# A change to a kernel

A Trainium2 kernel in raw Bass. Each change is traced through the code before it is run; then its result is given, and at the end why.

## The inputs

From the reference program:

~~~python
D_MODEL = 1024
BATCH = 1
SEQ = 512
DEPTH = 1
CONV_DIM = D_MODEL
CONV_KERNEL = 31
SSM_EXPAND = 2
SSM_DIM = SSM_EXPAND * D_MODEL
SSM_HEAD_DIM = 64
SSM_HEADS = SSM_DIM // SSM_HEAD_DIM
SSM_GROUPS = 4
SSM_STATE = 128
SSM_CONV = 4
SSM_CHUNK = 128
SSM_BC = 2 * SSM_GROUPS * SSM_STATE
FFN_DIM = 2816
FFN_CONV = 3
DN_ALPHA = (2 * DEPTH) ** 0.25
DN_BETA = (8 * DEPTH) ** -0.25
LN_EPS = 1e-5
RMS_EPS = 1e-5
IN_SIZES = (2 * CONV_DIM, SSM_DIM, SSM_DIM + SSM_BC, SSM_HEADS, D_MODEL, D_MODEL)
IN_DIM = sum(IN_SIZES)
DEPTH_2 = 2
N_META = 16
MIX_WIDTH = D_MODEL
ATTN_WIDTH = MIX_WIDTH // 2
CONV_WIDTH = MIX_WIDTH - ATTN_WIDTH
HEAD_DIM = 64
N_Q_HEADS = ATTN_WIDTH // HEAD_DIM
N_KV_HEADS = 2
GROUP = N_Q_HEADS // N_KV_HEADS
KV_WIDTH = N_KV_HEADS * HEAD_DIM
CONV_GROUPS = 8
CONV_K = 3
WINDOW = 128
BLOCK = 128
LEAD_PAD = BLOCK - N_META
ROPE_THETA = 500000.0
ROT_DIM = HEAD_DIM // 4
D_FF = 4 * D_MODEL
IN_WIDTH = ATTN_WIDTH + 2 * KV_WIDTH + 3 * CONV_WIDTH
def setup_inputs(seed=0):
    out = dict(first_inputs(seed))
    for name, value in second_inputs(seed + 1).items():
        if name != "x":
            out[name + "_2"] = value
    return out
def setup_inputs(seed=0):
    import zlib
    import numpy as np
    out = dict(_drawn_inputs(seed))
    spreads = {}
    factors = {'conv_dw_b': 4.177,
     'conv_ln_g': 3.74,
     'conv_ln_b': 7.72,
     'ssm_conv_b': 6.191,
     'ssm_d': 6.994,
     'ssm_norm_w': 3.715,
     'ffn_dw_b': 6.411,
     'sinks_2': 8.0}
    for name, (base, spread) in spreads.items():
        noise = np.random.default_rng([zlib.crc32(name.encode()), seed]).standard_normal(out[name].shape)
        drawn = base * np.exp(spread * noise) if base else spread * noise
        out[name] = __import__('jax').numpy.asarray(drawn.astype(out[name].dtype))
    for name, factor in factors.items():
        out[name] = (out[name] * factor).astype(out[name].dtype)
    return out
~~~

## The kernel

This version passes the check below. Parts that the changes do not touch are left out, as marked.

~~~python
import math
from contextlib import ExitStack
import numpy as np
import concourse.bass as bass
from concourse import mybir
F32 = mybir.dt.float32
F32R = mybir.dt.float32r
ALU = mybir.AluOpType
ACT = mybir.ActivationFunctionType
AX_X = mybir.AxisListType.X
P = 128
D = 1024
KD = D // P
# ... lines 14 to 16 left out
GROUPS, STATE, CHUNK = 4, 128, 128
CHUNKS = T // CHUNK
GH = HEADS // GROUPS
GP = GH // 2
XBC = SSM + 2 * GROUPS * STATE
XT, BT0, CT0, XBCT = SSM // P, SSM // P, SSM // P + GROUPS, XBC // P
# ... lines 23 to 29 stand in the diff
FFN = 2816
FT = FFN // P
ALPHA = 2.0 ** 0.25
LAYERS = 2
# ... lines 34 to 36 left out
L = T + META
# ... lines 38 to 48 left out
UNIT = 16 * P
class Stage:
    def __init__(self, name, u0, first_tiles, n, nm, nk):
        self.name, self.u0, self.z0, self.n, self.nm, self.nk = name, u0, first_tiles, n, nm, nk
    def slot(self, s):
        return (self.u0 + s) % 2
    def used(self, i, s):
        return (self.u0 + s) // 2 + i
def make_plan(device=False):
    plan, u, z = {}, 0, 0
    ahead = [("dt", 1, 1, KD), ("glu0", 1, 2, KD), ("xbc", XBCT // 2, 2, KD), ("z_glu", 4 * GROUPS - 1, 2, KD)]
    first = ahead if device else [("dt", 1, 1, KD), ("xbc", XBCT // 2, 2, KD), ("z_glu", 4 * GROUPS, 2, KD)]
    first += [("gate_b", KD // 2, 2, KD), ("ssm_out", KD, 1, XT), ("gate_a", KD // 2, 2, KD),
# ... lines 62 to 65 left out
    for name, n, nm, nk in first + [(f"{a}_{l}", n, nm, nk) for l in range(LAYERS) for a, n, nm, nk in layer]:
        plan[name] = Stage(name, u, z, n, nm, nk)
# ... lines 68 to 70 left out
PLAN, UNITS = make_plan()
WORK, _ = make_plan(True)
def _source():
    glu, z = [PLAN["z_glu"].u0 + 2 * j + j % 2 for j in range(KD)], [PLAN["z_glu"].u0 + 2 * j + 1 - j % 2 for j in range(KD)]
    order = [0, glu[0], *range(1, PLAN["z_glu"].u0)]
    for g in range(GROUPS):
        order += [glu[2 * g + 1], z[2 * g], z[2 * g + 1], *glu[2 * g + 2:2 * g + 3]]
    order += range(len(order), UNITS)
# ... lines 79 to 84 stand in the diff
    for name, n in [("ln_in_g", KD), ("ln_in_b", KD), ("conv_w", KD * TAPS), ("conv_b", KD), ("conv_ln_g", KD),
                    ("conv_ln_b", KD), ("ssm_w", XBCT * 4), ("ssm_b", XBCT), ("ssm_d", XT), ("ssm_norm", XT),
                    ("ln1_g", KD), ("ln1_b", KD), ("ffn_w", 2 * FT * 3), ("ffn_b", 2 * FT), ("ln2_g", KD),
# ... lines 88 to 95 left out
CONST1 = {"ident": 0, "ones": 128, "causal": 256, "last": 384}
# ... lines 97 to 99 left out
def build(nc, xT, metaT, wstream, cols_d, heads_d, const1_d, const2_d, acs_d, outT):
    ctx = ExitStack()
    with ctx:
        sems = {}
        def sem(name):
            sems[name] = ctx.enter_context(nc.semaphore(name))
            return sems[name]
        top = [1280]
        def fixed(name, n, dt=F32):
            at = top[0]
            top[0] += 4 * n + (-4 * n) % 256
            return nc.alloc_sbuf_tensor_at(name, [P, n], dt, offset=at)
# ... lines 112 to 117 stand in the diff
        ahi = fixed("ahi", KD * L, F32R)
        alo = fixed("alo", KD * L, F32R)
        mu, std, rstd = (nc.alloc_sbuf_tensor_at(name, [P, L], F32, offset=top[0] + 4 * L * j)
                         for j, name in enumerate(("mu", "std", "rstd")))
        R = top[0] + 12 * L + (-12 * L) % 256
        R_END = 228200 // 32 * 32
        def at(name, off, n, dt=F32, parts=P):
            assert R + off + 4 * n <= R_END, (name, R + off + 4 * n - R_END)
            return nc.alloc_sbuf_tensor_at(name, [parts, n], dt, offset=R + off)
        TB = 4 * T
# ... lines 128 to 143 left out
        dt_raw = at("dt_raw", ssd0, T, parts=32)
        acs_rows = at("acs_rows", ssd0 + TB, T, parts=32)
        a_diag = at("a_diag", ssd0 + 2 * TB, HEADS, parts=32)
        dtt = [at(f"dtt{s}", ssd0 + 3 * TB + 4 * P * s, P) for s in range(7)]
        heads = at("heads", ssd0 + 31 * TB, 8, parts=32)
# ... lines 149 to 169 left out
        gb = at("gb", ssd0 + 8 * TB, KD * T)
# ... lines 171 to 180 left out
        assert (2 * FT + 4 + KD) * TB <= H0
# ... lines 182 to 210 left out
        ya = at("ya", s0 + 5 * LB, 4 * L)
        rstd_sq = mu
        spare = [((e - 8 * UNIT) // 256 * 256, (e - 4 * UNIT) // 256 * 256) for e in ((KD + FFH) * LB, (KD + 2 * FFH) * LB)]
# ... lines 214 to 219 stand in the diff
            return PS[0:parts, b * 512 + off:b * 512 + off + n]
        def wide(b):
            return PS[:, b * 512:(b + 2) * 512].rearrange("p (a c) -> p a c", a=2)[:, :, 0:HALF]
        class Span:
            def __init__(self, meta):
                self.first, self.n, self.parts = (0, L, 2) if meta else (META, T, 1)
                self.width = self.n // self.parts
            def of(self, t, k):
                return t[:, k * L + self.first:(k + 1) * L]
            def half(self, t, k, h, stride=L):
                c = k * stride + self.first * (stride == L) + h * self.n // 2
# ... lines 231 to 233 left out
            def fit(self, ap):
                return split2(ap) if self.parts == 2 else ap
            def psum(self, b):
# ... lines 237 to 242 stand in the diff
                return stage.slot(u % 2) * 4
            if stage.nm == 1:
                return 4 + 2 * (u % 2)
            return 4 * ((u + stage.n // 2 - 1) % 2) if stage.nk == KD and stage.name[0] == "o" else 4 * (u % 2)
# ... lines 247 to 268 left out
        causal, last_row = const1[:, 256:384], const1[:, 384:512]
        const_in, params_in, meta_in, const2_in = sem("const_in"), sem("params_in"), sem("meta_in"), sem("const2_in")
        glu_lo = sem("glu0_half_lo")
# ... lines 272 to 277 stand in the diff
        turn = {"pool": sem("turn_pool")}
        class Counter:
            def __init__(self, s, base=0):
                self.sem, self.base = s, base
        def norm_sems(name, what="pe act dve hi lo"):
            return {a: sem(f"{name}_{a}") for a in what.split()}
        def after(eng, counter, value):
            eng.wait_ge(counter.sem, value + counter.base)
# ... lines 286 to 339 left out
        def hold(eng, s, value, who):
            if isinstance(s, Counter):
                s, value = s.sem, value + s.base
            if isinstance(value, int):
                assert value >= 0
                if value > 0:
                    eng.wait_ge(s, value)
            else:
                eng.wait_ge(s, value)
                eng.sem_inc(turn[who])
        def units(stage, body, first=0, end=None):
            for u in range(first, stage.n if end is None else end):
                body(u // 2, u % 2)
        @block.sync
        def _(sp):
            for j in range(X_PARTS):
                c = slice(j * KD // X_PARTS * T, (j + 1) * KD // X_PARTS * T)
# ... lines 357 to 366 stand in the diff
                                 ).then_inc(raw_in[s], 16)
            for u in range(UNITS // 2 * 2, UNITS):
                sp.wait_ge(lo_ready, u - 1)
                sp.dma_start(raw[u % 2][:, :], wstream[u]).then_inc(raw_in[u % 2], 16)
            last = span_of(LAYERS - 1)
            for h in range(2):
                for k in range(KD):
                    if pool_adds(h, k):
                        sp.wait_ge(yg_ok, XT + h * KD + k + 1)
                    else:
                        after(sp, layers[-1]["n_mpost"]["dve"], h * KD + k + 1)
                    sp.dma_start(outT[:, k, h * T // 2:(h + 1) * T // 2], last.half(hres, k, h)).then_inc(out_done, 16)
            sp.wait_ge(out_done, 32 * KD)
        @block.gpsimd
        def _(pool):
            def low(u):
                pool.wait_ge(hi_ready, u + 1)
                pool.wait_ge(lo_ready, u)
                nc.gpsimd.tensor_tensor(wlo[u % 2][:, :], raw[u % 2][:, :], whi[u % 2][:, :].bitcast(F32),
                                        ALU.subtract).then_inc(lo_ready, 1)
            half = slice(0, KD * P)
            pool.wait_ge(raw_in[1], 16)
# ... lines 389 to 392 left out
            pool.wait_ge(hi_ready, 1)
            nc.gpsimd.tensor_tensor(dt_block(wlo[0]), dt_block(raw[0]), dt_block(whi[0]).bitcast(F32), ALU.subtract
                                    ).then_inc(lo_ready, 1)
            half = slice(KD * P, UNIT)
            pool.wait_ge(hi_ready, 2)
            nc.gpsimd.tensor_tensor(wlo[1][:, half], raw[1][:, half], whi[1][:, half].bitcast(F32), ALU.subtract
                                    ).then_inc(lo_ready, 1)
            with pool.Fori(0, GROUPS) as g:
                def gated(j):
                    hold(pool, y_ok, g * GP + (j + 1), "pool")
                    hold(pool, zs_ok, 2 * g + (j // 2 + 1), "pool")
                    t = cut(xbc, g * (GP * T) + j * T, T)
# ... lines 405 to 410 stand in the diff
                    after(pool, n["sq"], k + 1)
                    nc.gpsimd.drain()
# ... lines 413 to 417 left out
            last = span_of(LAYERS - 1)
            for h in range(2):
                for k in range(KD if h == 0 else POOL_ADDS):
                    after(pool, layers[-1]["n_mpost"]["dve"], h * KD + k + 1)
                    r = last.half(hres, k, h)
                    nc.gpsimd.tensor_tensor(r, r, last.half(zres, k, h), ALU.add).then_inc(yg_ok, 1)
        @block.tensor
        def _(pe):
            def passes(out, w, blk, hi, lo, first, last):
                wh, wl = (t[:, blk * P:(blk + 1) * P] for t in w)
                n = len(out)
                for o, h in zip(out, hi):
                    nc.tensor.matmul(o, wh, h, start=first, stop=False)
                for o, h in zip(out, lo):
                    nc.tensor.matmul(o, wh, h, start=False, stop=False)
                for j in range(n):
# ... lines 434 to 448 stand in the diff
            def half_tile(stage, w, u, m, h, ks, hi, lo, span, stride, done=None):
                for k in ks:
                    mm = passes([bank(split_banks(stage, span, u) + 2 * m + h, span.n // 2)], w, m * stage.nk + k,
                                [span.half(hi, k, h, stride)], [span.half(lo, k, h, stride)], k == 0, k == stage.nk - 1)
                if done is not None:
                    mm.then_inc(done, 1)
            def linear(stage, hi, lo, width, parts=1, ready=None, together=0, hooks=None, amid=None,
                       end=None, stride=None, first=0, begun=0, behind=0):
                hooks, amid, end = hooks or {}, amid or {}, end or stage.n
                all_k = range(stage.nk)
                def unit(i, s):
                    claim(stage, i, s)
# ... lines 461 to 467 stand in the diff
                        for s in units:
                            for m in range(stage.nm):
                                tile(stage, hi, lo, width, parts, s, m, [k], None, stride, first)
                straight = max([2 if ready else 0] + [u + 1 for u in (*hooks, *amid)])
                straight = min(straight + straight % 2, end)
                for u in range(begun, straight):
                    i, s = u // 2, u % 2
                    if ready and u == 0:
# ... lines 476 to 479 left out
                        early((0,), range(together, behind or stage.nk))
                        if behind:
                            claim(stage, 0, 1)
                        for k in range(behind, stage.nk if behind else 0):
                            early((0,), [k])
                            early((1,), [k - behind])
                    elif (together or behind) and u == 1:
                        for m in range(stage.nm):
                            tile(stage, hi, lo, width, parts, 1, m, range(together or stage.nk - behind, stage.nk), None,
                                 stride, first)
# ... lines 490 to 563 left out
            def first_units(stage, w, n, span, amid):
                for h in range(2):
                    both = range(KD - 3 if h else KD if w[1] is not w2[stage.slot(1)] else 0)
                    orders = [(k, (0, 1)) for k in both] + [(k, (u,)) for u in range(2) for k in range(len(both), KD)]
                    for step, (k, us) in enumerate(orders):
                        after(pe, n["lo"], h * KD + k + 1)
                        for u in us:
                            if h == 0 and k == 0:
                                pe.wait_ge(lo_ready, stage.u0 + u + 1)
# ... lines 573 to 586 left out
            def unscaled(n, stage, span=every, end=None):
# ... lines 588 to 591 left out
                linear2(stage, ahi, alo, span, normed(n), 4, {1: sums}, {2: lambda: after(pe, n["std"], 1)}, end,
                        stride=L, first=span.first)
# ... lines 594 to 622 left out
            pe.wait_ge(lo_ready, 1)
            for k in range(KD):
                after(pe, n_in["lo"], k + 1)
                mm = dt_tile(k)
                if k == KD - 1:
                    mm.then_inc(unit_done, 1)
                tile(WORK["glu0"], ahi, alo, T, 1, 0, 0, [k])
            pe.wait_ge(lo_ready, 2)
# ... lines 631 to 654 left out
                tile(WORK["gate_b"], ahi, alo, T, 1, 0, m, range(KD), 4 + 2 * WORK["gate_b"].slot(0))
# ... lines 656 to 753 left out
            linear(WORK["ssm_out"], yn_hi, yn_lo, T, ready=lambda k: pe.wait_ge(ylo_ok, k + 1), behind=XT // 2)
# ... lines 755 to 764 left out
            for i in range(KD // 2):
                for t in range(2):
                    hold(pe, psum_free[0], (stage.u0 + 1) // 2 + 2 * i + (t - 1), "pe")
                    for s in range(2):
# ... lines 769 to 778 left out
                        mm.then_inc(unit_done, 1)
            shifted_rows(n_2, r2_ok, res2, sums_2)
            spin(11, 6)
            for l, y in enumerate(layers):
# ... lines 783 to 793 left out
                def part(u, m, ks=range(KD)):
                    if m == 0 and ks[0] == 0:
                        i, s = (u - 1) // 2, (u - 1) % 2
                        pe.wait_ge(lo_ready, stage.u0 + u + 1)
# ... lines 798 to 902 left out
                for h in range(2):
                    for u in (2, 3):
# ... lines 905 to 907 left out
                        for m in range(2):
                            half_tile(stage, w2[slot], u, m, h, range(KD), ahi, alo, span, L,
                                      (unit_done if m else tile0_done) if h else layer_sems["half_done"])
# ... lines 911 to 916 left out
                for h in range(2):
                    if h:
                        linear2(WORK[f"up{h}_{l}"], ahi, alo, span, stride=L, first=span.first)
# ... lines 920 to 923 left out
                sums_at = stage.slot(0) * 4 + 2 if span.parts == 2 else 1
                for h in range(2):
                    for u in (KD - 2, KD - 1):
# ... lines 927 to 929 left out
                        for ks in (range(FFH // 2), range(FFH // 2, FFH)):
                            half_tile(stage, w2[slot], u, 0, h, ks, f2hi, f2lo, span, span.n,
                                      (unit_done if h else layer_sems["half_done"]) if ks[0] else None)
                            if h and u == KD - 2 and ks[0] == 0:
# ... lines 934 to 937 left out
        def _(act):
# ... lines 939 to 941 left out
            def split_next(stage, i, s):
                if isinstance(i, int) and stage.u0 + 2 * i + s + 2 >= UNITS:
                    hold(act, unit_done, stage.u0 + s + 2 * i + 1, "act")
# ... lines 945 to 951 stand in the diff
                    split_next(stage, i, s)
                    body(i, s, stage.slot(s))
                units(stage, unit, first, end)
# ... lines 955 to 962 left out
            def ln_std(n, pe_odd=True):
                after(act, n["pe"], 1 + KD if pe_odd else 2)
                nc.scalar.activation(std[:, 0:P], bank(6, P), ACT.Sqrt, bias=col("eps5", 0), scale=1.0 / D
                                     ).then_inc(n["act"].sem, 1)
            def carried(n, dst, tiles=range(FIRST, KD)):
                for k in tiles:
                    c = slice(k * T, (k + 1) * T)
                    nc.scalar.activation(dst[:, c], alo[:, c].bitcast(F32), ACT.Copy, scale=ALPHA).then_inc(n["hi"].sem, 1)
# ... lines 971 to 979 left out
            def shifted_copies(n):
                after(act, n["pe"], 5)
                nc.scalar.activation(rstd[:, 0:T], bank(5), ACT.Copy).then_inc(n["act"].sem, 1)
                after(act, n["dve"], OFF)
                nc.scalar.activation(mu[:, 0:T], bank(4), ACT.Copy).then_inc(n["act"].sem, 1)
            def ln_out(n, src, g, b, func, dst, hi, tiles=range(KD), pe_odd=True, count=None):
                for k in tiles:
                    after(act, n["dve"], (summed(pe_odd) + 1 if count is None else count) + k + 1)
                    nc.scalar.activation(dst(k), src[:, k * T:(k + 1) * T], func, bias=col(b, k), scale=col(g, k))
                    if hi is not None:
                        drain()
                        nc.scalar.activation(hi[:, k * T:(k + 1) * T], dst(k), ACT.Copy).then_inc(n["hi"].sem, 1)
                    else:
# ... lines 993 to 1003 stand in the diff
                nc.scalar.activation(span.cols(sq3[q % 2], h), src, ACT.Square).then_inc(n["sq"].sem, 1)
            def root_half(n, nk, h, b, span):
                after(act, n["pe"], h + 1)
                nc.scalar.activation(span.cols(std, h), bank(b, span.n // 2), ACT.Sqrt, bias=col("eps6", 0),
                                     scale=1.0 / (nk * P)).then_inc(n["std"].sem, 1)
            def fold_half(post, n, g, k, h, span):
                after(act, post["dve"], h * KD + k + 1)
                nc.scalar.activation(span.half(ahi, k, h), span.half(hres, k, h), ACT.Copy, scale=col(g, k)
                                     ).then_inc(n["hi"].sem, 1)
# ... lines 1013 to 1017 left out
            def root(n, nk, b, span=every):
                after(act, n["pe"], 1)
                nc.scalar.activation(span.fit(std[:, 0:span.n]), span.psum(b), ACT.Sqrt, bias=col("eps6", 0),
                                     scale=1.0 / (nk * P)).then_inc(n["std"].sem, 1)
            def fold(n, g, k, span=every):
                t = span.of(hres, k)
                nc.scalar.activation(span.of(ahi, k), t, ACT.Copy, scale=col(g, k)).then_inc(n["hi"].sem, 1)
# ... lines 1025 to 1033 left out
            act.wait_ge(raw_in[0], 16)
            nc.scalar.activation(dt_block(whi[0]), dt_block(raw[0]), ACT.Copy).then_inc(hi_ready, 1)
            act.wait_ge(raw_in[1], 16)
            nc.scalar.activation(whi[1][:, KD * P:UNIT], raw[1][:, KD * P:UNIT], ACT.Copy).then_inc(hi_ready, 1)
# ... lines 1038 to 1045 left out
            def dt_exponential():
# ... lines 1047 to 1050 left out
                nc.scalar.activation(dtt[1][:, :], dtt[0][:, :], ACT.Exp, scale=-1.0).then_inc(dt_exp, 1)
                nc.scalar.activation(a_diag[:, :], const1[0:32, 0:32], ACT.Copy, scale=heads[:, 2:3]).then_inc(dt_exp, 1)
            stage = WORK["xbc"]
            def xbc_unit(i, s, slot):
                for m in range(2):
                    k = 4 * i + (2 * s + m)
                    nc.scalar.activation(cut(xbc, 2048 * i + (2 * s + m) * T, T), bank(2 * slot + m), ACT.Identity,
                                         bias=col("ssm_b", k), scale=col("ssm_w", 4 * k + 3)).then_inc(conv4_acc, 1)
# ... lines 1059 to 1069 left out
            nc.scalar.activation(acs_rows[:, :], bank(6, parts=32), ACT.Copy).then_inc(acs_out, 1)
            nc.scalar.activation(tok[:, 0:128], bank(4, P, P), ACT.Copy).then_inc(acs_out, 1)
# ... lines 1072 to 1083 left out
            def x_copy(g, j):
                nc.scalar.activation(x_slot[j % 2][:, :], cut(xbc, g * (GP * T) + j * T, T), ACT.Copy).then_inc(x_ok, 1)
            def group_start(g):
                nc.scalar.activation(b_slot[:, :], cut(xbc, g * T + BT0 * T, T), ACT.Copy).then_inc(b_ok, 1)
# ... lines 1088 to 1098 left out
            for g in range(GROUPS):
# ... lines 1100 to 1119 left out
                def head(q):
# ... lines 1121 to 1128 left out
                    for c in range(CHUNKS):
                        cs = slice(c * CHUNK, (c + 1) * CHUNK)
# ... lines 1131 to 1139 left out
                def bt_copy():
                    hold(act, bt_ps, g + 1, "act")
                    hold(act, st_ps, g, "act")
                    nc.scalar.activation(bt_sb[:, 0:384], bank(2, 384), ACT.Copy).then_inc(bt_ok, 1)
# ... lines 1144 to 1157 left out
                nc.scalar.activation(rstd[:, 0:1], ident[:, 0:1], ACT.Exp, scale=0.0)
# ... lines 1159 to 1175 left out
                    glu_unit(3)
            for s in range(2):
                act.wait_ge(acs_in[s], 16 * (HEADS // 2 + 1))
# ... lines 1179 to 1184 stand in the diff
                    o = nc.scalar.activation(dst[:, (2 * u + m) * T:(2 * u + m + 1) * T], bank(b + 2 * slot + m), ACT.Sigmoid)
                o.then_inc(psum_free[slot], 1)
            def y_high(tiles):
                for k in tiles:
                    act.wait_ge(y_normed, k + 1)
                    nc.scalar.activation(yn_hi[:, k * T:(k + 1) * T], xbc[:, k * T:(k + 1) * T], ACT.Copy
                                         ).then_inc(yhi_ok, 1)
            stage = WORK["gate_b"]
# ... lines 1193 to 1196 left out
            act.wait_ge(ss_ps, 1)
            nc.scalar.activation(rst[:, :], bank(4), ACT.Sqrt, bias=col("eps5", 0), scale=1.0 / (GP * P)
                                 ).then_inc(ss_std, 1)
# ... lines 1200 to 1214 stand in the diff
            gate(stage, 1, ga)
            ln_squares(n_conv, vout, pe_odd=False)
            gate(stage, 2, ga)
# ... lines 1218 to 1223 left out
            sigmoids(stage, 3, ga)
            def mix_unit(i, s, slot):
                for m in range(2):
                    hold(act, mix_ok, 4 * i + (2 * s + m + 1), "act")
                    c = 2048 * i + (2 * s + m) * T
                    nc.scalar.activation(cut(mixhi, c, T), cut(gb, c, T), ACT.Copy).then_inc(mixhi_ok, 1)
            evacuate(WORK["conv_out"], mix_unit)
# ... lines 1231 to 1242 left out
            def up_unit(i, s, slot):
                for m in range(2):
                    k = 2 * i + (s + m * FT)
                    hold(act, flo_ok, 2 * i, "act")
                    nc.scalar.activation(fg[s][m][:, :], bank(2 * slot + m), ACT.Identity, bias=col("ffn_b", k),
                                         scale=col("ffn_w", 3 * k + 2)).then_inc(fa_ok, 1)
# ... lines 1249 to 1251 left out
                nc.scalar.activation(cut(fhi, 2 * T * i + s * T, T), fg[s][1][:, :], ACT.Copy).then_inc(fhi_ok, 1)
# ... lines 1253 to 1257 left out
            last = stage_d.n - 1
# ... lines 1259 to 1271 left out
            for l, y in enumerate(layers):
# ... lines 1273 to 1277 left out
                for u in range(3):
# ... lines 1279 to 1282 left out
                    act.wait_ge(unit_done, stage.u0 + u + 1)
# ... lines 1284 to 1313 left out
                def token_rms(b):
# ... lines 1315 to 1318 left out
                    nc.scalar.activation(small[:, 48 + b:49 + b], small[:, 48 + b:49 + b], ACT.Sqrt, bias=col("eps6", 0),
                                         scale=1.0 / 512).then_inc(y["astd_ok"].sem, 1)
                def turned_y(b):
                    after(act, y["yt_ps"], b - n0 // 2 + 1)
                    t0_, skip = max(b * WIN - LEAD, 0), LEAD if b == 0 else 0
                    for j in range(4):
                        o = nc.scalar.activation(ya[:, j * L + t0_:j * L + t0_ + WIN - skip],
                                                 bank(far if b == NB - 1 else far + 3, WIN - skip, j * P + skip), ACT.Copy,
                                                 scale=col(f"attn_g_{l}", j))
# ... lines 1328 to 1357 left out
                for k in range(4):
                    nc.scalar.activation(span.of(ahi, k), span.of(ya, k), ACT.Copy
                                         ).then_inc(y["n_attn"]["hi"].sem, 1)
                for k in range(4):
                    after(act, y["n_conv"]["dve"], k + 1)
                    nc.scalar.activation(ahi[:, (4 + k) * L:(5 + k) * L], nv[k % 2][:, :], ACT.Copy
                                         ).then_inc(y["n_conv"]["hi"].sem, 1)
# ... lines 1365 to 1371 left out
                def out_half(u, h, m):
# ... lines 1373 to 1376 left out
                    else:
                        act.wait_ge(unit_done, stage.u0 + u + 1)
# ... lines 1379 to 1410 left out
                for h in range(2):
# ... lines 1412 to 1424 left out
                    def first_relus(s):
                        act.wait_ge(unit_done, stage.u0 + s + 1)
# ... lines 1427 to 1490 left out
        def _(dve):
            drain = nc.vector.drain
            v = nc.vector
            def low(s, n, after_pool=None):
                hold(dve, hi_ready, n + 1, "dve")
                if after_pool is not None:
                    dve.wait_ge(lo_ready, after_pool)
                v.tensor_tensor(wlo[s][:, :], raw[s][:, :], whi[s][:, :].bitcast(F32), ALU.subtract
                                ).then_inc(lo_ready, 1)
            def low_at(u, after_pool=False):
                low(u % 2, u, u if after_pool else None)
            def low_next(stage, i, s):
                low(stage.slot(s), 2 * i + (stage.u0 + s + 2))
            def tap(acc, ps, w, sh, n=T):
                return v.scalar_tensor_tensor(acc[:, sh:n], ps[:, 0:n - sh], w, acc[:, sh:n], ALU.mult, ALU.add)
            def layer_norm(n, src, hi, lo, each=None, pe_odd=True, units=(), late=None):
# ... lines 1507 to 1524 left out
                def act_low(k):
# ... lines 1526 to 1529 left out
                    v.tensor_tensor(lo[:, c], src[:, c], hi[:, c].bitcast(F32), ALU.subtract).then_inc(n["lo"].sem, 1)
# ... lines 1531 to 1565 left out
            def shifted_norm(n, src, lo, each, rows, copied):
# ... lines 1567 to 1589 left out
                def act_low(k):
                    after(dve, n["hi"], FIRST + k + 1)
                    c = slice(k * T, (k + 1) * T)
                    v.tensor_tensor(lo[:, c], src[:, c], ahi[:, c].bitcast(F32), ALU.subtract).then_inc(n["lo"].sem, 1)
# ... lines 1594 to 1610 left out
            def lows(n, k, src, first, span=every):
                after(dve, n["hi"], k + 1)
                v.tensor_tensor(span.of(alo, first + k), src, span.of(ahi, first + k).bitcast(F32), ALU.subtract
                                ).then_inc(n["lo"].sem, 1)
# ... lines 1615 to 1622 left out
            def low_spare(j, u):
                dve.wait_ge(hi_ready, u + 1)
                v.tensor_tensor(wx[j][1][:, :], raw[u % 2][:, :], wx[j][0][:, :].bitcast(F32), ALU.subtract
                                ).then_inc(lo_ready, 1)
# ... lines 1627 to 1631 left out
            def residual_half(n, g, span, h, hn, hg, beside):
# ... lines 1633 to 1635 left out
                def low_half(k):
                    if hn is not None:
                        after(dve, hn["hi"], h * KD + k + 1)
                        v.scalar_tensor_tensor(span.half(alo, k, h), span.half(hres, k, h), col(hg, k),
                                               span.half(ahi, k, h).bitcast(F32), ALU.mult, ALU.subtract
                                               ).then_inc(hn["lo"].sem, 1)
# ... lines 1642 to 1668 left out
            def fold(n, g, k, span):
                after(dve, n["hi"], k + 1)
                v.scalar_tensor_tensor(span.of(alo, k), span.of(hres, k), col(g, k), span.of(ahi, k).bitcast(F32),
                                       ALU.mult, ALU.subtract).then_inc(n["lo"].sem, 1)
# ... lines 1673 to 1700 left out
            def long_taps(tiles, a, b, start=None):
                for w in range(a, b) if start is None else [start + k for k in range(a, b)]:
                    drain()
                    for u in tiles:
                        src, acc = cut(vpad, u * VW + w, T), cut(vout, u * T, T)
                        wc = col("conv_w", u * TAPS + w)
                        if isinstance(w, int) and w == 0:
                            v.tensor_scalar(acc, src, wc, col("conv_b", u), ALU.mult, ALU.add)
                        else:
                            v.scalar_tensor_tensor(acc, src, wc, acc, ALU.mult, ALU.add)
# ... lines 1711 to 1779 left out
            late_tiles = [u for u in range(2, KD, 2)]
# ... lines 1781 to 1870 left out
            long_taps([KD - 1], TAPS_AT[1], LAST_TAPS[0])
# ... lines 1872 to 1877 left out
            low_next(stage, 2 * g, 1)
# ... lines 1879 to 1882 left out
            long_taps([KD - 1], *LAST_TAPS[0:2])
            y_out(3)
            low_next(stage, 2 * g + 1, 0)
# ... lines 1886 to 1888 left out
            stage_b = WORK["gate_b"]
            low_at(stage_b.u0 + 2)
            long_taps([KD - 1], *LAST_TAPS[1:3])
            dve.wait_ge(ss_std, 1)
            v.reciprocal(rst[:, :], rst[:, :]).then_inc(ss_rec, 1)
# ... lines 1894 to 1901 stand in the diff
            for k in range(XT):
                c = slice(k * T, (k + 1) * T)
                if k % GP == 0:
# ... lines 1905 to 1908 left out
                    y_low(k - 2)
            y_low(XT - 2)
            y_low(XT - 1)
# ... lines 1912 to 1931 stand in the diff
                add_up(vout[:, u * T:(u + 1) * T], vout_ok)
            low_at(stage_a.u0 + 2)
            low_at(stage_a.u0 + 3)
            layer_norm(n_conv, vout, chi, clo, pe_odd=False, units=(stage_a.u0 + 4,), late=(4, stage_a.u0 + 5))
            stage_c = WORK["conv_out"]
            def mix_unit(i, s):
                slot = stage_c.slot(s)
                g = stage_c.u0 + s + 1
                for m in range(2):
# ... lines 1941 to 1943 left out
                    else:
                        hold(dve, unit_done, 2 * i + g, "dve")
# ... lines 1946 to 1949 left out
                    v.tensor_tensor(cut(gb, c, T), cut(gb, c, T), cut(ga, c, T), ALU.add).then_inc(mix_ok, 1)
                low_next(stage_c, i, s)
                for m in range(2):
                    c = 2048 * i + (2 * s + m) * T
                    hold(dve, mixhi_ok, 4 * i + (2 * s + m + 1), "dve")
                    v.tensor_tensor(cut(mixlo, c, T), cut(gb, c, T), cut(mixhi, c, T).bitcast(F32), ALU.subtract
# ... lines 1956 to 1958 left out
            def w_o_tile(k):
# ... lines 1960 to 1962 left out
                else:
                    dve.wait_ge(unit_done, stage_w.u0 + u + 1)
# ... lines 1965 to 2025 left out
            def down_tile(k):
# ... lines 2027 to 2032 left out
                dve.wait_ge(unit_done, 2 * k + stage_d.u0 + 2)
# ... lines 2034 to 2055 left out
            for l, y in enumerate(layers):
# ... lines 2057 to 2066 left out
                w2 = f"conv2_w_{l}"
# ... lines 2068 to 2091 left out
                def gated(j):
                    dve.wait_ge(unit_done, stage.u0 + 4 + j)
# ... lines 2094 to 2105 left out
                def b_gate(j):
# ... lines 2107 to 2109 left out
                    else:
                        dve.wait_ge(unit_done, stage.u0 + u + 1)
# ... lines 2112 to 2267 left out
                for u in range(KD - 2):
                    slot = stage.slot(u % 2)
                    dve.wait_ge(unit_done, stage.u0 + u + 1)
# ... lines 2271 to 2277 left out
                def zadd(u, h):
                    if h:
                        dve.wait_ge(unit_done, stage.u0 + u + 1)
# ... lines 2281 to 2320 left out
def _stream(i):
# ... lines 2322 to 2328 left out
    gate_a, gate_b = (_blocks(w_in[:, o[j]:o[j + 1]]) for j in (4, 5))
# ... lines 2330 to 2332 left out
    def pairs(stage, b, order=None):
# ... lines 2334 to 2443 left out
~~~

## The check

Each version is built for the chip and then run in the instruction-level simulator with its race detector on. The run must end, and the outputs must be finite and agree with the reference within bounds. A version can fail by a data race, a semaphore race, a deadlock, NaN or inf, wrong values, a read of memory that it has not written, or a refusal by the build. The simulator fills memory that was never written with NaN and refuses most reads of bytes that still belong to an earlier tile.

## Change 1, to the kernel above

~~~diff
--- before.py
+++ after.py
@@ -23,7 +23,7 @@
 TAPS = 31
 TAPS_AT = [0, 4, 5, 8, 9, 11, 13, 16, 31]
 LAST_TAPS = [9, 13, 16]
-LOWS_AT = (3, 10)
+OUT_TAPS = (0, 8, 16, 22, 28)
 TAPS_GATE = 3
 FIRST_TAPS = 3
 POOL_ADDS = 5
@@ -79,6 +79,7 @@
     assert sorted(order) == list(range(UNITS))
     return order
 SOURCE = _source()
+CAST0, CASTS = WORK["ssm_out"].u0, 6
 COLS = {}
 def _place_cols():
     at = 0
@@ -112,6 +113,7 @@
         const1 = fixed("const1", N1)
         cols = fixed("cols", NCOLS + 8)
         scrap = iter(8 * [cols[:, NCOLS + j:NCOLS + j + 1] for j in range(8)])
+        raw_at = [top[0], top[0] + 4 * UNIT]
         raw = [fixed(f"raw{s}", UNIT) for s in range(2)]
         whi = [fixed(f"whi{s}", UNIT, F32R) for s in range(2)]
         wlo = [fixed(f"wlo{s}", UNIT, F32R) for s in range(2)]
@@ -214,6 +216,8 @@
         spare.append(((KD + 2 * FFH) * LB, s0 + 3 * LB + (-s0 - 3 * LB) % 256))
         wx = [(at(f"whx{j}", o, UNIT, F32R), at(f"wlx{j}", o1, UNIT, F32R)) for j, (o, o1) in enumerate(spare)]
         w2 = [(whi[j], wlo[j]) for j in range(2)]
+        w_raw = tuple(nc.alloc_sbuf_tensor_at(f"w_raw_{a}", [P, UNIT], F32R, offset=raw_at[j]) for j, a in enumerate(("hi", "lo")))
+        w3 = [w_raw, w2[CAST0 % 2], w2[(CAST0 + 1) % 2]]
         assert a0 + 16384 + 2048 * NB <= s0 and s0 + 9 * LB <= H0, (a0, s0, H0)
         PS = ctx.enter_context(nc.psum_tensor("PS", [P, 8 * 512], F32))
         def bank(b, n=512, off=0, parts=P):
@@ -237,6 +241,12 @@
                 return wide(b) if self.parts == 2 else bank(b)
             def tile(self, slot, m):
                 return self.psum((slot * 2 + m) * self.parts)
+        def by_cast(u):
+            return CAST0 <= u < CAST0 + CASTS
+        def weights(u):
+            return w3[(u - CAST0) % 3] if by_cast(u) else w2[u % 2]
+        def raw_loads(u):
+            return 16 * (u // 2 + 1 - (CASTS // 2 if u >= CAST0 + CASTS else 0))
         every = Span(True)
         def split_banks(stage, span, u):
             if span.parts == 2:
@@ -272,6 +282,7 @@
         x_in_s = [sem(f"x_loaded{j}") for j in range(X_PARTS)]
         raw_in = [sem(f"raw_in{s}") for s in range(2)]
         hi_ready, lo_ready = sem("whi_ready"), sem("wlo_ready")
+        cast_in = [sem(f"cast_in{j}") for j in range(3)]
         unit_done, tile0_done = sem("unit_done"), sem("tile0_done")
         psum_free = [sem(f"psum_free{s}") for s in range(2)]
         out_done = sem("out_done")
@@ -357,10 +368,10 @@
                 sp.dma_start(x_in[:, c], xT[:, c]).then_inc(x_in_s[j], 16)
             sp.dma_start(raw[1][:, :], wstream[SOURCE[1]]).then_inc(raw_in[1], 16)
             sp.dma_start(raw[0][:, 0:KD * P], wstream[SOURCE[0]][:, 0:KD * P]).then_inc(raw_in[0], 16)
-            for u in range(2, WORK["gate_b"].u0 + 1):
+            for u in (*range(2, CAST0), CAST0 + CASTS):
                 sp.wait_ge(lo_ready, u - 1)
                 sp.dma_start(raw[u % 2][:, :], wstream[SOURCE[u]]).then_inc(raw_in[u % 2], 16)
-            with sp.Fori((WORK["gate_b"].u0 + 1) // 2, UNITS // 2) as i:
+            with sp.Fori((CAST0 + CASTS + 1) // 2, UNITS // 2) as i:
                 for s in range(2):
                     sp.wait_ge(lo_ready, 2 * i + s - 1)
                     sp.dma_start(raw[s][:, :], wstream[bass.ds(2 * i + s, 1)].rearrange("a p n -> (a p) n")
@@ -405,6 +416,23 @@
                     nc.gpsimd.tensor_tensor(t, t, zs[j][:, :], ALU.mult).then_inc(yg_ok, 1)
                 for j in range(GP):
                     gated(j)
+            def cast(j):
+                if j == 0:
+                    pool.wait_ge(lo_ready, CAST0)
+                else:
+                    pool.wait_ge(unit_done, CAST0 + j - 2)
+                nc.gpsimd.dma_start(w3[j % 3][0][:, :], wstream[CAST0 + j]).then_inc(cast_in[j % 3], 16)
+            def added(j):
+                pool.wait_ge(hi_ready, CAST0 + j + 1)
+                nc.gpsimd.dma_start(w3[j % 3][1][:, :], wstream[CAST0 + j], accum_op=ALU.add
+                                    ).then_inc(cast_in[j % 3], 16)
+            cast(0)
+            cast(1)
+            added(0)
+            added(1)
+            for j in range(2, CASTS):
+                cast(j)
+                added(j)
             def add_squares(n, span):
                 a = acc2[:, 0:span.n]
                 for k in range(1, KD):
@@ -434,15 +462,20 @@
                     mm = nc.tensor.matmul(out[j], wl, hi[j], start=False, stop=last)
                 return mm
             def claim(stage, i, s):
-                hold(pe, lo_ready, stage.u0 + s + 1 + 2 * i, "pe")
+                if by_cast(stage.u0 + 2 * i + s):
+                    j = stage.u0 + 2 * i + s - CAST0
+                    pe.wait_ge(cast_in[j % 3], 32 * (j // 3 + 1))
+                    pe.sem_inc(lo_ready, 1)
+                else:
+                    hold(pe, lo_ready, stage.u0 + s + 1 + 2 * i, "pe")
                 hold(pe, psum_free[stage.slot(s)], stage.used(i, s), "pe")
-            def tile(stage, hi, lo, width, parts, s, m, ks, base=None, stride=None, first=0):
+            def tile(stage, hi, lo, width, parts, s, m, ks, base=None, stride=None, first=0, i=0):
                 slot = stage.slot(s)
                 base = slot * 2 * parts if base is None else base
                 out = [bank(base + m * parts + h, width) for h in range(parts)]
                 for k in ks:
                     cs = [k * (stride or width * parts) + first + h * width for h in range(parts)]
-                    mm = passes(out, w2[slot], m * stage.nk + k, [hi[:, c:c + width] for c in cs],
+                    mm = passes(out, weights(stage.u0 + 2 * i + s), m * stage.nk + k, [hi[:, c:c + width] for c in cs],
                                 [lo[:, c:c + width] for c in cs], k == 0, k == stage.nk - 1)
                 if ks[-1] == stage.nk - 1:
                     mm.then_inc(tile0_done if m < stage.nm - 1 else unit_done, 1)
@@ -461,7 +494,7 @@
                     for m in range(stage.nm):
                         if m and isinstance(i, int) and 2 * i + s in amid:
                             amid[2 * i + s]()
-                        tile(stage, hi, lo, width, parts, s, m, all_k, None, stride, first)
+                        tile(stage, hi, lo, width, parts, s, m, all_k, None, stride, first, i)
                 def early(units, ks):
                     for k in ks:
                         ready(k)
@@ -945,7 +978,7 @@
                     return
                 slot = stage.slot(s)
                 hold(act, unit_done, stage.u0 + s + 1 + 2 * i, "act")
-                hold(act, raw_in[slot], 16 * i + 16 * ((stage.u0 + s) // 2 + 2), "act")
+                hold(act, raw_in[slot], raw_loads(stage.u0 + 2 * i + s + 2), "act")
                 nc.scalar.activation(whi[slot][:, :], raw[slot][:, :], ACT.Copy).then_inc(hi_ready, 1)
             def evacuate(stage, body, first=0, end=None):
                 def unit(i, s):
@@ -993,11 +1026,11 @@
                         drain()
                         fold(layers[0]["n_pre"], "mix_pre_0", k)
             def split_spare(j, u):
-                act.wait_ge(raw_in[u % 2], 16 * (u // 2 + 1))
+                act.wait_ge(raw_in[u % 2], raw_loads(u))
                 nc.scalar.activation(wx[j][0][:, :], raw[u % 2][:, :], ACT.Copy).then_inc(hi_ready, 1)
             def split_unit(u, done):
                 act.wait_ge(unit_done, done)
-                act.wait_ge(raw_in[u % 2], 16 * (u // 2 + 1))
+                act.wait_ge(raw_in[u % 2], raw_loads(u))
                 nc.scalar.activation(whi[u % 2][:, :], raw[u % 2][:, :], ACT.Copy).then_inc(hi_ready, 1)
             def square_half(n, q, h, src, span):
                 after(act, n["acc"], q - 1)
@@ -1179,6 +1212,10 @@
             def gate(stage, u, dst):
                 split_next(stage, u // 2, u % 2)
                 sigmoids(stage, u, dst)
+            def negated(j):
+                act.wait_ge(cast_in[j % 3], 32 * (j // 3) + 16)
+                hi, lo = w3[j % 3]
+                nc.scalar.activation(lo[:, :], hi[:, :].bitcast(F32), ACT.Copy, scale=-1.0).then_inc(hi_ready, 1)
             def sigmoids(stage, u, dst, b=0):
                 slot = stage.slot(u % 2)
                 for m in range(2):
@@ -1200,15 +1237,26 @@
             sigmoids(stage, 0, gb, 4)
             gate(stage, 1, gb)
             y_high(range(0, 3))
-            gate(stage, 2, gb)
+            negated(0)
+            act.wait_ge(unit_done, stage.u0 + 3)
+            sigmoids(stage, 2, gb)
             y_high(range(3, 9))
-            gate(stage, 3, gb)
+            negated(1)
+            act.wait_ge(unit_done, stage.u0 + 4)
+            sigmoids(stage, 3, gb)
             y_high(range(9, XT))
+            negated(2)
             def ssm_out_unit(i, s, slot):
                 hold(act, ring_used, 2 * i, "act")
                 nc.scalar.activation(ring[s][:, :], bank(2 * slot), ACT.Copy).then_inc(psum_free[slot], 1)
                 drain().then_inc(ring_ok, 1)
-            evacuate(WORK["ssm_out"], ssm_out_unit)
+            stage = WORK["ssm_out"]
+            for u in range(CASTS - 2):
+                act.wait_ge(unit_done, stage.u0 + u + 1)
+                ssm_out_unit(u // 2, u % 2, stage.slot(u % 2))
+                if u + 3 < CASTS:
+                    negated(u + 3)
+            evacuate(stage, ssm_out_unit, CASTS - 2)
             stage = WORK["gate_a"]
             conv_out = (vout, "conv_ln_g", "conv_ln_b", ACT.Silu, lambda k: vout[:, k * T:(k + 1) * T], chi)
             gate(stage, 0, ga)
@@ -1894,8 +1942,6 @@
             low_at(stage_b.u0 + 3)
             long_taps(late_tiles, 0, TAPS_GATE)
             def y_low(k):
-                if k in LOWS_AT:
-                    low_at(stage_b.u0 + 4 + LOWS_AT.index(k))
                 dve.wait_ge(yhi_ok, k + 1)
                 c = slice(k * T, (k + 1) * T)
                 v.tensor_tensor(yn_lo[:, c], xbc[:, c], yn_hi[:, c].bitcast(F32), ALU.subtract).then_inc(ylo_ok, 1)
@@ -1912,20 +1958,21 @@
             v.memset(acc1[:, :], 0.0)
             for u in (0, 1, 3, 5):
                 add_up(vout[:, u * T:(u + 1) * T], vout_ok)
-            n = (TAPS - TAPS_GATE) // 4
-            assert 4 * n + TAPS_GATE == TAPS
             stage_s = WORK["ssm_out"]
             for i in range(0, KD // 2):
+                n, w = OUT_TAPS[i + 1] - OUT_TAPS[i], OUT_TAPS[i] + TAPS_GATE
                 for s in range(2):
-                    w0, w1 = (n + 1) // 2 * s, n if s else (n + 1) // 2
-                    low_next(stage_s, i, s)
-                    long_taps(late_tiles, w0, w0 + 2, n * i + TAPS_GATE)
+                    if 2 * i + s + 2 == CASTS:
+                        dve.wait_ge(lo_ready, CAST0 + CASTS)
+                    if 2 * i + s + 2 >= CASTS:
+                        low_next(stage_s, i, s)
+                    long_taps(late_tiles, s * n // 2, s * n // 2 + 2, w)
                     hold(dve, ring_ok, 2 * i + (s + 1), "dve")
                     t = cut(gb, 2 * T * i + s * T, T)
                     v.tensor_tensor(t, t, ring[s][:, :], ALU.mult).then_inc(ring_used, 1)
-                    long_taps(late_tiles, w0 + 2, w1, n * i + TAPS_GATE)
-                    w = LAST_TAPS[2] + 2 * (2 * i + s)
-                    long_taps([KD - 1], w, min(w + 2, TAPS))
+                    long_taps(late_tiles, s * n // 2 + 2, (s + 1) * n // 2, w)
+                    last = LAST_TAPS[2] + 2 * (2 * i + s)
+                    long_taps([KD - 1], last, min(last + 2, TAPS))
             stage_a = WORK["gate_a"]
             drain()
             for u in (*late_tiles, KD - 1):
~~~

### Trace

1. Hunks in order.
- `LOWS_AT` becomes `OUT_TAPS`.
- `CAST0 = ssm_out.u0`, `CASTS = 6`.
- `raw_at`: offsets of `raw0`, `raw1`.
- `w_raw_hi`, `w_raw_lo` (F32R) lie over `raw0`, `raw1`; `w3 = [w_raw, w2[CAST0%2], w2[(CAST0+1)%2]]`.
- Helpers `by_cast`, `weights`, `raw_loads`.
- Semaphores `cast_in[0..2]`.
- SP skips the loads of units CAST0..CAST0+5.
- Pool: `cast(j)` DMAs into hi, `added(j)` accumulates into lo.
- PE: `claim` waits on `cast_in` and increments `lo_ready`; `tile` takes `i`.
- ACT: `raw_in` targets from `raw_loads`; `negated`; new gate_b and ssm_out sequence.
- DVE: lows of the cast units removed, one wait on `lo_ready` added, tap ranges from `OUT_TAPS`.

2. Numbers. Units: dt 1, glu0 1, xbc 24/2 = 12, z_glu 15, so gate_b.u0 = 29 and CAST0 = C = 33; ssm_out is units 33..40. Cast units 33..38 use w_raw, w2[1], w2[0], w_raw, w2[1], w2[0]. `raw_at[1] = top + 8192`, a multiple of 256, so it equals the offset of `raw1`. The cast reads `wstream[33+j]` without `SOURCE`: the permuted prefix is 2 + 12 + 15 = 29 entries, so SOURCE is the identity from 29 on. No new space is taken.

3. Legality. F32 into F32R: the Trainium skill, "DMA: Bandwidth & Descriptors", states that a float32r destination always casts, and that cast and accumulate are GpSimd-only. Both DMAs are on `nc.gpsimd`. `added` casts and accumulates in one transfer; on that combination the Trainium skill does not say. `negated` writes -hi from SBUF to an F32R tile on ScalarE; hi is already rounded, so lo = round(w - hi), provided the DMA rounds as the ACT copy does.

4. SP loads. Python loop: 2..32, then 39 after `lo_ready >= 38`. `Fori(20, ...)` starts at unit 40 after `lo_ready >= 39`. Three loads are skipped per slot (33, 35, 37 and 34, 36, 38). Slot 1 before unit 39: units 1..31, 16 loads; 39 is the 17th; `raw_loads(39) = 16*(19+1-3) = 272`. Slot 0: 0..32, 17 loads; `raw_loads(40) = 16*18`. Both match. The old `split_next` target 16i + 16((u0+s)//2+2) equals `raw_loads(u+2)` below C. The counts agree.

5. `hi_ready`. `gate(stage,1)` splits unit 32, giving 33. `negated(0..5)` give 34..39. `added(j)` waits for C+j+1 = 34+j, exactly the `negated(j)` increment. `evacuate(stage, ..., 4)` splits 39 (u=4) and 40 (u=5), giving 40 and 41; DVE `low` for unit 39 waits `hi_ready >= 40`. All increments come from ACT engine instructions, in FIFO order.

6. `lo_ready`. DVE `low_at(32)` gives 33. PE claims of 33..38 give 34..39 by `pe.sem_inc`. Can two incrementers interleave? Claim 33 waits `cast_in[0] >= 32`, behind `cast(0)`, behind `lo_ready >= 33`, so DVE's last low precedes it. DVE's low of 39 stands behind `dve.wait_ge(lo_ready, 39)` at i=2, s=0. `claim` for unit 39 waits 40, met only by that low. Each value has one source.

7. `cast_in`. Per slot: cast 16, add 32, cast 48, add 64. `cast(3)` waits `unit_done >= 34`, after PE saw 32; `added(3)` follows `negated(3)`, which waited 48. No two DMAs are in flight on one semaphore.

8. Overwrites by `cast(j)` and `negated(j)`.
- j=0: `raw0` held unit 32, last read by low(32), which followed `hi_ready >= 33`; `lo_ready >= 33` closes it. `raw1` (unit 31) was read by low(31), earlier on DVE, and `negated(0)` is behind `cast_in[0] >= 16`.
- j=1: `whi[1]` held unit 31; wait `unit_done >= 32` means 31 is done. DVE's low(31) read precedes PE's claim of 31.
- j=2: `whi[0]` held 32; wait 33.
- j=3, 4, 5: waits 34, 35, 36 cover units 33, 34, 35, the previous users of the same pair.
With `behind`, units 33 and 34 interleave; `early` passes i = 0, so `weights` gives w3[0] and w3[1], and 33 gets its last k first.

9. Return to the raw path. Does load 39 into `raw1` overwrite `w_raw_lo` while unit 36 still reads it? The wait is `lo_ready >= 38`, from the claim of 37. The Trainium skill, "PSUM — Partial Sum Buffer", warns that a sequencer increment is no completion signal for earlier matmuls. So the order must come from the wait before it: claim 37 (j=4) waits `cast_in[1] >= 64`, from `added(4)`. On the pool queue `added(4)` follows `cast(4)` (`unit_done >= 35`, unit 34 done) and `hi_ready >= 38`. `negated(4)` runs in ACT's loop at u=1 after `unit_done >= 35`. `cast(5)` with wait 36 comes later in the pool program. So the chain proves only unit 34 complete. Matmuls of units 35 and 36 are issued before `pe.sem_inc`, and 36's 48 matmuls (3 passes, 16 k) reading `w_raw` may be in flight. The `psum_free` hold comes after the increment and does not help. SP then writes `raw1` with nothing tying it to the completion of unit 36. The suspicion stands.
Load 40 into `raw0` waits 39, from claim 38: `cast_in[2] >= 64`, behind `cast(5)` and `negated(5)`, both at `unit_done >= 36`, unit 35 done. Unit 36's reads of `w_raw_hi` are again uncovered; `unit_done >= 37` appears in neither chain.

10. Later splits. `whi[1]` for 39 follows `unit_done >= 38` (unit 37 done); `whi[0]` for 40 follows 39. DVE's writes to `wlo` follow those through `hi_ready`. Closed.

11. Deadlock. `negated(0)` needs `lo_ready >= 33`, from `low_at(32)`, which needs the split in `gate(1)`, already issued; the SSM work before it is in left-out lines. `negated(1)`, `negated(2)` need `unit_done` 32 and 33, gate_b work; `added(0)` and `added(1)` precede `cast(2)` and need only earlier ACT steps. `y_high(9..)` precedes `negated(2)`. DVE's wait for 39 at i=2: claim 38 needs claim 37 past `psum_free` of unit 35, whose evacuation needs `ring_used >= 2`, given at i=0. No cycle. The removed `split_next` waits in gates 2 and 3 are restored as `unit_done >= u0+3`, `u0+4`.

12. Taps. n = 8, 8, 6, 6; w = 3, 11, 19, 25. For n=8: 0-2, 2-4, 4-6, 6-8. For n=6: 0-2, 2-3, 3-5, 5-6. Coverage 3..30, each once. All ssm_out indices are Python ints, so `by_cast` evaluates.

13. Weighing. Counts, values and liveness close. The open fault is step 9: SP's loads of units 39 and 40 into `raw1` and `raw0` against TensorE's reads of `w_raw` for unit 36, ordered only by a sequencer `pe.sem_inc`. The cast-with-accumulate DMA and the aliasing of `raw` are lesser unknowns with no printed line against them. Forecast: a data race on those bytes.

Verdict before the run: it fails with a data race (chance of passing: 30 in 100).

### Result

The version failed with a data race.

~~~text
RaceCondition: Single-core race (core 0)
WRITE(raw1_52) without proper synchronization with prior op READ(w_raw_lo_169) which is PE instruction #2091, but this WRITE is only synchronized with PE instructions through #2040. The current op is SDMA packets on HWDGE queue of SP (qSPDynamicHW) engines 0,1,2,3,4,5,6,7,8,9,10,11,12,13,14,15 (#37 on engine 0).
Prior Instruction I-2766 :  PE Matmult out=[dt.float32@PS_set:[[4096, 128], [1, 512]]] in=[dt.float32r@yn_hi_93_set:[[8192, 128], [1, 512]], dt.float32r@w_raw_lo_169_set:[[2048, 128], [1, 128]]] start_tensor_calc=False stop_tensor_calc=False tile_size=(128, 128) tile_position=(0, 0) 
Current Instruction I-242 :  SP DMACopy wait:S[wlo_ready]>=38 out=[dt.float32@raw1_52_set:[[2048, 128], [1, 2048]]] in=[dt.float32@weights_set+10223616:[[2048, 128], [1, 2048]]] queue=qSPDynamicHW mode=Copy oob_is_err=True cce_op=AluOpType.bypass single_packet=False ant_dge_precooked=True  update:S[raw_in1]+=16
~~~

## Trying a fix

Step 9 found this fault: the SP load into raw1_52, behind wlo_ready >= 38, is ordered through PE #2040, while PE #2091 reads w_raw_lo_169. A repair must wait for unit 36, unit_done >= 37, before load 39; load 40 into raw0 follows on SP.

~~~diff
--- before.py
+++ after.py
@@ -371,4 +371,6 @@
             for u in (*range(2, CAST0), CAST0 + CASTS):
                 sp.wait_ge(lo_ready, u - 1)
+                if u == CAST0 + CASTS:
+                    sp.wait_ge(unit_done, CAST0 + (CASTS - 1) // 3 * 3 + 1)
                 sp.dma_start(raw[u % 2][:, :], wstream[SOURCE[u]]).then_inc(raw_in[u % 2], 16)
             with sp.Fori((CAST0 + CASTS + 1) // 2, UNITS // 2) as i:
~~~

The bound is 33 + 3 + 1 = 37, raised by the last matmul of unit 36, the last reader of both w_raw tiles. SP program order carries it to load 40. Unit 36 needs neither load, so no cycle arises, and no count changes. The remaining risk is a hidden fault: a later reuse of the weight tiles, a symbolic unit number in weights or raw_loads, or the rounding of the accumulating DMA. Chance of passing: 82 in 100.

The patched version passed the check.

The pass confirms that `unit_done >= 37` closes the reported race and that SP's program order suffices for load 40 into `raw0`. It cures the fault with an increment attached to unit 36's last matmul. It gives up only starting loads 39 and 40 before unit 36 completes; the casts stay. The pass met none of the forecast's hidden faults; the patched version was not run on a chip.

## Why change 1 failed

The deciding rule is in the Trainium skill, "PSUM — Partial Sum Buffer": a sequencer increment follows the dispatch of earlier matmuls, not their completion. Before the change, `.then_inc(lo_ready, 1)` of `low`, the last reader of `raw`, protected these bytes; the change gave that count to `pe.sem_inc(lo_ready, 1)`. A chip is exposed too, since the load can overwrite weights that unit 36 still reads (not run).

The trace in hindsight. Step 9 decided it, and it holds: it named the buffer, the wait and the end of the chain.

The load of unit 40 into `raw0`, also raised in step 9, was not reported, because the check stopped at the earlier load.

Step 5's starting count of 33 for `hi_ready` and step 11's liveness rested partly on left-out lines.

Step 3's doubts about a DMA that casts and accumulates, and about its rounding, are settled for the build and the simulator by the patched version's pass; on a chip they are not run.

To carry over. When a buffer gains an alias that TensorE reads, check that the next DMA into those bytes is ordered, directly or through a chain of waits, after a completion increment of the last matmul reading them or of a later one, or after an explicit TensorE drain behind it. When a semaphore's increment moves from `.then_inc` to `sem_inc`, recheck what each of its waiters still learns.
